# A change to a kernel

A Trainium2 kernel in raw Bass. Each change is traced through the code before it is run; then its result is given, and at the end why.

## The inputs

From the reference program:

~~~python
D_MODEL = 1024
BATCH = 1
SEQ = 256
DEPTH = 2
CTX_LEN = 256
GRID_W = 64
HEAD_DIM = 64
N_Q_HEADS = 4
N_KV_HEADS = 2
Q_PER_KV = N_Q_HEADS // N_KV_HEADS
Q_W = N_Q_HEADS * HEAD_DIM
KV_W = N_KV_HEADS * HEAD_DIM
FOURIER_GROUPS = 4
FOURIER_GROUP_W = 64
F_W = FOURIER_GROUPS * FOURIER_GROUP_W
N_BRANCH = 4
BRANCH_W = 256
IN_W = 3 * (Q_W + 2 * KV_W) + F_W + N_BRANCH * D_MODEL
Q_BLOCK = 128
WINDOW = 128
NA_KH_MAX = 8
NA_KW = 16
ROPE_THETA = 10000.0
N_EXPERTS = 16
EXPERT_FF = 1024
EC_CAPACITY = 2
N_MOD = 6
DN_ALPHA = (2 * DEPTH) ** 0.25
DN_BETA = (8 * DEPTH) ** -0.25
LN_EPS = 1e-6
RMS_EPS = 1e-6
NEG_INF = -1e30
DEEPNORM_ALPHA = (2 * DEPTH) ** 0.25
DEEPNORM_BETA = (8 * DEPTH) ** -0.25
LN_EPS_2 = 1e-5
CONV_CH = D_MODEL
CONV_WIDTH = 31
SSM_INNER = D_MODEL
SSM_HEAD_DIM = 64
SSM_HEADS = SSM_INNER // SSM_HEAD_DIM
SSM_GROUPS = 2
SSM_HPG = SSM_HEADS // SSM_GROUPS
SSM_STATE = 128
SSM_CONV = 4
SSM_CHUNK = 128
EVEN_MIX = CONV_CH + SSM_INNER
GLA_HEADS = 4
def setup_inputs(seed=0):
    out = dict(first_inputs(seed))
    for name, value in second_inputs(seed + 1).items():
        if name != "x":
            out[name + "_2"] = value
    return out
def setup_inputs(seed=0):
    import zlib
    import numpy as np
    out = dict(_drawn_inputs(seed))
    spreads = {}
    factors = {'ctx': 8.0,
     'c_ctx': 3.891,
     'b_mod': 8.0,
     'qk_gain': 8.0,
     'sink_logit': 64.0,
     'na_rpb': 8.0,
     'even_conv_b_2': 8.0,
     'even_conv_ln_g_2': 8.0,
     'even_conv_ln_b_2': 8.0,
     'even_ssm_conv_b_2': 8.0,
     'even_d_skip_2': 8.0,
     'even_ssm_norm_g_2': 8.0,
     'odd_b_gate_2': 5.736,
     'odd_head_norm_g_2': 25.251}
    for name, (base, spread) in spreads.items():
        noise = np.random.default_rng([zlib.crc32(name.encode()), seed]).standard_normal(out[name].shape)
        drawn = base * np.exp(spread * noise) if base else spread * noise
        out[name] = __import__('jax').numpy.asarray(drawn.astype(out[name].dtype))
    for name, factor in factors.items():
        out[name] = (out[name] * factor).astype(out[name].dtype)
    return out
~~~

## The kernel

This version passes the check below. Parts that the changes do not touch are left out, as marked.

~~~python
from contextlib import ExitStack
import numpy as np
import concourse.bass as bass
from concourse import mybir
F32 = mybir.dt.float32
U32 = mybir.dt.uint32
ALU = mybir.AluOpType
ACT = mybir.ActivationFunctionType
AX = mybir.AxisListType
P = 128
D = 1024
KT = D // P
S = 256
# ... lines 14 to 16 left out
RING = 8
# ... lines 18 to 27 left out
GLA_CHUNK, GLA_TAU = 64, 16.0
# ... lines 29 to 37 left out
    at, out = 0, {}
# ... lines 39 to 49 left out
CON, NCON = columns([
    ("ident", P), ("eps", 2), ("mean", P), ("near", 64), ("iota", CAP), ("chunked", P), ("carry", S),
# ... lines 52 to 59 left out
    used, last, places = {}, {}, []
# ... lines 61 to 64 left out
        last[s] = j
# ... lines 66 to 69 left out
def constants():
    out = np.zeros((P, NCON), np.float32)
    def put(name, value):
        at, width = CON[name]
        out[:, at:at + width] = np.asarray(value, np.float64).reshape(P, width)
    p = np.arange(P)
    put("ident", np.eye(P))
    put("eps", np.broadcast_to([EPS1, EPS2], (P, 2)))
# ... lines 78 to 86 left out
    same = (p[:, None] // 64 == p[None] // 64)
# ... lines 88 to 94 left out
    first = np.clip(p % 64 - 8, 0, 48)[:, None]
    kc = np.arange(64)[None]
    put("near", np.where((kc >= first) & (kc < first + 16), 0.0, NEG))
    put("causal", p[None] >= p[:, None])
    put("iota", np.broadcast_to(np.arange(CAP), (P, CAP)))
    put("chunked", (p[None] >= p[:, None]) & (p[:, None] // GLA_CHUNK == p[None] // GLA_CHUNK))
    put("carry", np.broadcast_to(t % GLA_CHUNK != 0, (P, S)))
# ... lines 102 to 141 left out
    tiles = w.transpose(0, 2, 1).reshape(DEPTH, 48, P, D)
# ... lines 143 to 147 left out
def vectors(i):
    out = np.zeros((P, NVEC), np.float32)
    def put(name, value):
        at, width = VEC[name]
        value = np.asarray(value).reshape(-1, width)
        out[:value.shape[0], at:at + width] = value
    tiles = lambda v: v.reshape(-1, P).T
# ... lines 155 to 164 left out
    put("sink", np.broadcast_to(i["sink_logit"].reshape(1, -1), (P, DEPTH * 4)))
# ... lines 166 to 180 left out
UNITS_TO_PARKED = DEPTH * (7 + 16 + 7 + E * EXPERT_UNITS) + 8 + 2 - E // 2 * EXPERT_UNITS + 7
class Count:
    def __init__(self, engine):
        self.engine, self.n, self.turn, self.per = engine, {}, None, {}
    def at(self, sem, more=1, less=0):
        self.skip(sem, more)
        value = self.n[sem.name] - less
        assert value > 0, sem.name
        per = self.per.get(sem.name, 0)
        return value if self.turn is None or not per else self.turn * per + value
# ... lines 191 to 196 left out
        self.count, self.times, self.per = count, times, {s.name: k for s, k in per}
# ... lines 198 to 201 left out
        c.turn, c.per = self.fori.__enter__(), self.per
# ... lines 203 to 210 left out
        c.turn, c.per = None, {}
        return done
def build(nc, ap, out):
    units = ap["units"]
    n_units = units.shape[0] - PARKED
    with ExitStack() as ctx:
        def sb(name, *shape):
            return ctx.enter_context(nc.sbuf_tensor(name, [P, *shape], F32))
        def sem(name):
            return ctx.enter_context(nc.semaphore(name))
# ... lines 221 to 226 left out
        small = sb("small", 1216)
# ... lines 228 to 230 left out
        ps = ctx.enter_context(nc.psum_tensor("ps", [P, 8, 512], F32))
# ... lines 232 to 249 left out
        ident, mean = C("ident"), C("mean")
# ... lines 251 to 264 left out
        bias = part(14848, 8, S)
# ... lines 266 to 304 left out
        sig = [part(19476, 2, S), part(19988, 2, S)]
        unit16 = part(20500, S, rows=16)
        xbc = part(9492, 12, S)
        mixin = part(12564, 2 * KT, S)
        xdt = part(16660, TB, D)
        cb = part(18708, 2, 384)
# ... lines 311 to 316 stand in the diff
        fold, leftover = t2[:, KT - 2:KT, :], small[:, 768:1024]
        mem = h[:, :, S:]
        xq, xk = part(0, KT, S), part(6400, KT, S)
        xp = [part(2048 + 512 * c, TB, S) for c in range(4)]
        xv = part(4352, TB, D)
        xpT = [part(8448 + 512 * c, TB, S) for c in range(4)]
# ... lines 323 to 336 left out
        rstd = small[:, 512:1024]
        wr = part(0, KT, 2, 32, of=small)
        beta = small[0:64, 1192:1193]
        turned_logits = part(20352, S, rows=64)
        tick = small[:, 1160:1192]
        es, nsink = small[:, 1140:1148], small[:, 1148:1156]
        mx, sums, rec = small[:, 1024:1032], small[:, 1032:1040], small[:, 1040:1048]
# ... lines 344 to 348 left out
        memory_loaded = sem("memory_loaded")
# ... lines 350 to 376 left out
        dve_to_pe = sem("operands_ready")
        dve_to_act = sem("arguments_ready")
        act_to_dve = sem("functions_ready")
        act_to_pe = sem("act_operands_ready")
        pe_to_dve = sem("sums_ready")
# ... lines 382 to 391 left out
        squares_summed = sem("squares_summed")
        scaled = sem("scaled")
        normed = sem("normed_by_scalar")
        tail_normed = sem("normed_by_vector")
        variances_ready = sem("variances_ready")
# ... lines 397 to 402 stand in the diff
        go_ready = sem("gla_normed")
        keys_kept = sem("memory_keys_kept")
        memory_exps = sem("memory_exps_ready")
        xo_ready = sem("memory_mix_kept")
        head_done = sem("head_done")
# ... lines 408 to 427 left out
        def _(sp):
# ... lines 429 to 442 left out
            first, gap = 2 * RING, UNITS_TO_PARKED + RING
# ... lines 444 to 451 left out
            whole = first + (gap - first) // RING * RING
            rounds(first, whole, 0)
# ... lines 454 to 517 left out
        def _(pe):
# ... lines 519 to 613 left out
            def modulation():
# ... lines 615 to 623 left out
                pe.wait_ge(dve_to_pe, at(dve_to_pe))
                for t in range(2):
                    for n in range(2):
                        last = nc.tensor.transpose(ps[:, g, t * UC + n * P:t * UC + (n + 1) * P],
                                                   mrow[n][:, t * P:(t + 1) * P], ident)
                last.then_inc(pe_to_dve, 1)
            pe.wait_ge(dve_to_pe, at(dve_to_pe))
# ... lines 631 to 644 left out
            def prepare(l, T):
# ... lines 646 to 677 left out
                pe.wait_ge(dve_to_pe, at(dve_to_pe))
# ... lines 679 to 689 left out
            def mix_branches(l, T):
# ... lines 691 to 723 left out
                def mix(i):
                    k, b, t = pairs[i]
                    n = i // 2
                    first = 0 if b < TB else TB
# ... lines 728 to 781 left out
            def layer(l):
# ... lines 783 to 824 left out
                pe.wait_ge(dve_to_pe, at(dve_to_pe))
# ... lines 826 to 831 left out
                pe.wait_ge(dve_to_pe, at(dve_to_pe))
# ... lines 833 to 848 left out
                pe.wait_ge(dve_to_pe, at(dve_to_pe))
# ... lines 850 to 854 left out
                pe.wait_ge(dve_to_pe, at(dve_to_pe))
                outputs = [(kt, st) for kt in range(KT) for st in range(ns)]
                def gather(bank, q, columns):
                    for j, (kt, st) in enumerate(outputs[2 * ns * q:2 * ns * (q + 1)]):
                        for b in range(TB):
                            last = nc.tensor.matmul(ps[:, bank, j * P:(j + 1) * P],
# ... lines 861 to 868 left out
                pe.wait_ge(dve_to_pe, at(dve_to_pe))
                for q in range(4):
                    if q == 3:
                        pe.wait_ge(values_staged, 3 * l + 3)
                    for b in range(nb):
                        last = nc.tensor.transpose(ps[:, 4 + q, b * P:(b + 1) * P], wpick[:, b, q * P:(q + 1) * P], ident)
# ... lines 875 to 882 left out
                def scatter(kt, bank, of, row):
                    for st in range(ns):
                        last = nc.tensor.matmul(ps[:, bank, st * S:(st + 1) * S], y4[of][:, st, kt * P:(kt + 1) * P],
                                                wsel[:, row, st * S:(st + 1) * S].rearrange("p a n -> p (a n)"),
# ... lines 887 to 889 left out
                def two_groups(turn):
                    def chunks(bank, lo, lhsT):
                        w = [unit() for _ in range(beside)]
                        for kt in range(KT):
                            for j in range(beside):
                                last = nc.tensor.matmul(ps[j * slots:(j + 1) * slots, bank, lo:lo + UC],
# ... lines 896 to 912 left out
                    for half in range(TWO_GROUPS):
                        for e4 in range(GROUP):
# ... lines 915 to 927 left out
                            for p in range(pairs):
                                pe.wait_ge(hidden_ready, at(hidden_ready))
                                for t in range(2):
                                    last = nc.tensor.transpose(ps[:, 0 if p else 4, t * P:(t + 1) * P],
                                                               hv[:, p, t * P:(t + 1) * P], ident)
# ... lines 933 to 1008 left out
            def memory_attention(l):
                first = state["product"]
                own, score, turn_ = [2 * ((first + i) % 4) for i in (0, -1)], 2 * ((first + 1) % 4), 2 * ((first + 2) % 4)
                def pair():
# ... lines 1013 to 1016 left out
                    return own[(n - first) % 2]
# ... lines 1018 to 1027 left out
                def scores(c):
                    pe.wait_ge(products_taken, first + c + 1)
# ... lines 1030 to 1039 left out
                def turn(c):
                    pe.wait_ge(dve_to_pe, at(dve_to_pe))
                    for kb in range(TB):
                        for b in range(TB):
                            last = nc.tensor.transpose(ps[:, turn_ + c % 2, kb * S + b * P:kb * S + (b + 1) * P],
                                                       xp[c][:, b, kb * P:(kb + 1) * P], ident)
                    last.then_inc(pe_to_act, 1)
                mixes = (own[1], own[1] + 1, score, score + 1)
                def mix(c):
                    pe.wait_ge(act_to_pe, at(act_to_pe))
                    bank = mixes[c]
                    for j in range(2):
                        for kb in range(TB):
                            last = nc.tensor.matmul(ps[:, bank, j * S:(j + 1) * S],
# ... lines 1054 to 1085 left out
            def even_mixer():
# ... lines 1087 to 1092 left out
                for c in range(4):
# ... lines 1094 to 1097 left out
                    if c == 1:
                        g = claim()
                        pe.wait_ge(dve_to_pe, at(dve_to_pe))
                        for n, rows in enumerate((dtv, acs)):
                            for b in range(TB):
                                last = nc.tensor.transpose(ps[:, g, (2 * n + b) * 16:(2 * n + b + 1) * 16],
                                                           rows[:, b * P:(b + 1) * P], ident[0:16, 0:16])
# ... lines 1105 to 1109 left out
                pe.wait_ge(dve_to_pe, at(dve_to_pe))
                for b in range(TB):
                    g = claim()
                    for n in range(2):
                        for j in range(4):
                            last = nc.tensor.transpose(ps[:, g + n, j * P:(j + 1) * P],
                                                       xbc[:, 4 * n + j, b * P:(b + 1) * P], ident)
                    last.then_inc(pe_to_dve, 1)
                bank = claim()
                for g in range(2):
                    nc.tensor.matmul(ps[:, bank + g, 0:S], xbc[:, 8 + g, 0:P], xbc[:, 10 + g, :], start=True, stop=True)
                    last = nc.tensor.matmul(ps[:, bank + g, S:S + P], xbc[:, 8 + g, P:S], xbc[:, 10 + g, P:S],
# ... lines 1122 to 1124 left out
                base = 2 * (state["product"] % 4)
                outs = [(base + 2 + i) % 8 for i in range(4)]
                total = [(base + 6 + i) % 8 for i in range(2)]
                def spread(p):
                    if p >= 2:
                        pe.wait_ge(decay_ready, p - 1)
# ... lines 1131 to 1138 stand in the diff
                    for kt in range(KT):
                        last = nc.tensor.matmul(ps[:, base + p % 2, 0:S], w[:, kt, p % 2 * P:(p % 2 + 1) * P], mem[:, kt, :],
                                                start=(kt == 0), stop=(kt == KT - 1))
                    last.then_inc(units_used if p % 2 else pe_to_act, 1)
                pe.wait_ge(memory_loaded, 16 * (DEPTH + 1))
                spread(0)
                for p in range(KT):
# ... lines 1146 to 1150 left out
                    pe.wait_ge(dve_to_pe, at(dve_to_pe))
                    if p >= 2:
                        pe.wait_ge(y_tile_kept, p - 1)
                    for b in range(TB):
                        for j in range(2):
                            n = 2 * p + j
                            last = nc.tensor.matmul(ps[j * HD:(j + 1) * HD, outs[2 + p % 2], b * P:S],
                                                    xdt[:, b, n * HD:(n + 1) * HD],
                                                    decay[p % 2][:, j, S * b:S + P * b],
                                                    start=(b == 0), stop=(b == TB - 1))
                    last.then_inc(head_done, 1)
                for g in range(2):
                    pe.wait_ge(act_to_pe, at(act_to_pe))
                    for j in range(4):
                        last = nc.tensor.matmul(ps[:, total[g], 0:S], mean, t2[:, 4 * g + j, :],
                                                start=(j == 0), stop=(j == 3))
                last.then_inc(pe_to_dve, 1)
                def out_half(c, q, arrived=None, middle=None):
                    w = unit()
                    for j in range(2):
                        for kt in range(KT):
                            if arrived and j == 0:
                                arrived(kt)
                            last = nc.tensor.matmul(ps[:, outs[c], j * S:(j + 1) * S], w[:, kt, j * P:(j + 1) * P],
# ... lines 1175 to 1190 left out
                for c in range(4):
                    if c == 1:
                        g = claim()
                        assert g == outs[0]
# ... lines 1195 to 1198 left out
            def odd_mixer():
# ... lines 1200 to 1207 left out
                pe.wait_ge(dve_to_pe, at(dve_to_pe))
# ... lines 1209 to 1224 left out
                pe.wait_ge(dve_to_pe, at(dve_to_pe))
                g = claim()
                for b in range(TB):
                    for hd in range(4):
                        last = nc.tensor.transpose(ps[:, g + b, hd * P:(hd + 1) * P], kend[:, hd, b * P:(b + 1) * P], ident)
# ... lines 1230 to 1238 left out
                pe.wait_ge(dve_to_pe, at(dve_to_pe))
# ... lines 1240 to 1249 left out
                pe.wait_ge(dve_to_pe, at(dve_to_pe))
# ... lines 1251 to 1285 left out
        def _(act):
            count = Count(act)
            at = count.at
            def link(instruction):
                instruction.then_inc(act_step, 1)
                act.wait_ge(act_step, at(act_step))
# ... lines 1292 to 1294 left out
            def inverse_roots(*tiles):
# ... lines 1296 to 1299 left out
                for x in tiles:
                    last = A(x, x, ACT.Exp, scale=-0.5)
                last.then_inc(inverses_ready, 1)
            def normalize(x, sq, n, tiles, gain, shift, eps, table=None):
# ... lines 1304 to 1309 left out
                link(A(rstd[:, 0:n], ps[:, g + 1, 0:n], ACT.Ln, bias=eps))
                A(rstd[:, 0:n], rstd[:, 0:n], ACT.Exp, scale=-0.5).then_inc(inverses_ready, 1)
                if table:
                    nc.scalar.preload_act_table_set(table)
                for kt in range(NORM_ACT):
                    if kt % 2 == 0:
                        act.wait_ge(scaled, at(scaled))
                    A(tiles[:, kt, 0:n], x[:, kt, 0:n], ACT.Identity, bias=shift[:, kt:kt + 1],
                      scale=gain[:, kt:kt + 1]).then_inc(normed, 1)
                count.skip(scaled, (KT - NORM_ACT) // 2)
                state["product"] += 1
            def shifted_normalize(x, sq, n, tiles, gain, shift, eps):
# ... lines 1322 to 1329 left out
                link(A(rstd[:, 0:n], rstd[:, 0:n], ACT.Ln, bias=eps))
                A(rstd[:, 0:n], rstd[:, 0:n], ACT.Exp, scale=-0.5).then_inc(inverses_ready, 1)
                for kt in range(NORM_ACT):
                    if kt % 2 == 0:
                        act.wait_ge(scaled, at(scaled))
                    A(tiles[:, kt, 0:n], x[:, kt, 0:n], ACT.Identity, bias=shift[:, kt:kt + 1],
                      scale=gain[:, kt:kt + 1]).then_inc(normed, 1)
# ... lines 1337 to 1340 left out
            act.wait_ge(dve_to_act, at(dve_to_act))
            A(cs[:, :, 0:2], V("c").rearrange("p (k s) -> p k s", s=2), ACT.Tanh, scale=0.5).then_inc(act_to_dve, 1)
            def load_quarter(q):
                act.dma_start(quarter[q % 2].rearrange("p k n -> p (k n)"), ap["quarters"][q]).then_inc(quarter_loaded[q % 2], 16)
            def load_bias(l):
                for hd in range(4):
                    for b in range(TB):
                        for r in range(2):
                            first = 3 - 2 * b - r
                            act.dma_start(bias[64 * r:64 * (r + 1), hd * TB + b, :].rearrange("p (r c) -> p r c", c=64),
                                          ap["neighbours"][l, hd, first:first + 4].rearrange("r p c -> p r c"))\
# ... lines 1352 to 1355 left out
            A(slots[:, 0:2, :], conditions[0], ACT.Tanh, scale=0.5).then_inc(conditions_turned, 1)
# ... lines 1357 to 1361 left out
            def mix_branches(l, T):
# ... lines 1363 to 1366 left out
                def exps(i):
# ... lines 1368 to 1372 left out
                    act.wait_ge(dve_to_act, at(dve_to_act))
                    for j in range(2):
                        last = A(prob[i % 2][:, j, lo:512], ps[:, sb_ + j, lo:512], ACT.Exp, scale=HD ** -0.5,
                                 bias=mx[:, q + j:q + j + 1], accum_out=sums[:, q + j:q + j + 1])
                    if k == 1:
                        last = A(es[:, q:q + 2], es[:, q:q + 2], ACT.Exp)
# ... lines 1379 to 1399 left out
                for chunk in range(16):
                    done = 16 * l + chunk
                    if l == 0:
                        for j in range(2):
# ... lines 1404 to 1412 left out
                            A(gate[:, j, 0:T], ps[:, gb + j, 0:T], ACT.Tanh, scale=0.5).then_inc(gate_kept, 1)
                            copies(i)
                    else:
# ... lines 1416 to 1419 left out
                        A(gate[:, :, 0:T], ps[:, gb:gb + 2, 0:T], ACT.Tanh, scale=0.5).then_inc(gate_kept, 2)
                        copies(chunk)
            def layer(l):
# ... lines 1423 to 1434 left out
                act.wait_ge(dve_to_act, at(dve_to_act))
# ... lines 1436 to 1440 left out
                for kind in range(2):
                    act.wait_ge(dve_to_act, at(dve_to_act))
# ... lines 1443 to 1459 left out
                act.wait_ge(dve_to_act, at(dve_to_act))
                A(logit[:, 0:nb, :], logit[:, 0:nb, :], ACT.Exp).then_inc(act_to_dve, 1)
# ... lines 1462 to 1471 left out
                for q in range(4):
                    count.skip(gathered, 1)
                    if q % 2:
                        act.wait_ge(gathered, at(gathered, 0))
                        for j, (kt, st) in enumerate(outputs[2 * ns * q:2 * ns * (q + 1)]):
                            last = A(xs[:, kt, 0:GROUP, st * CAP:(st + 1) * CAP],
                                     ps[:, q, j * P:(j + 1) * P].rearrange("p (e n) -> p e n", n=CAP), ACT.Identity,
                                     scale=mod[:, l * 48 + 32 + kt, st:st + 1], bias=mod[:, l * 48 + 24 + kt, st:st + 1])
# ... lines 1480 to 1485 left out
                def two_groups():
                    for e8 in range(TWO_GROUPS * GROUP):
# ... lines 1488 to 1492 left out
                        for p in range(pairs):
                            act.wait_ge(units_used, at(units_used, beside))
                            A(sg[:, p, :], ps[:, p if pairs > 1 else e4 % 2, 0:UC], ACT.Tanh, scale=0.5)\
# ... lines 1496 to 1523 left out
            def memory_attention(l):
# ... lines 1525 to 1527 left out
                def exps(c):
                    act.wait_ge(dve_to_act, at(dve_to_act))
                    for b in range(TB):
                        last = A(xp[c][:, b, :], ps[:, score + c % 2, b * S:(b + 1) * S], ACT.Exp, scale=1.0 / 16,
                                 bias=mx[:, 2 * c + b:2 * c + b + 1], accum_out=sums[:, 2 * c + b:2 * c + b + 1])
# ... lines 1533 to 1544 left out
            def even_mixer():
                load_log_exp()
                A(nega, V("a_log")[0:16, :], ACT.Exp)
                act.wait_ge(dve_to_act, at(dve_to_act))
                A(dtc, dts, ACT.Exp, scale=-1.0).then_inc(act_to_dve, 1)
                act.wait_ge(dve_to_act, at(dve_to_act))
                A(dts, acs, ACT.Ln).then_inc(act_to_dve, 1)
                nc.scalar.preload_act_table_set("exp_and_others")
                state["product"] += 1
                def gates(use, g):
                    if use >= 2:
                        act.wait_ge(sig_taken, use - 1)
                    A(sig[use % 2], ps[:, g:g + 2, 0:S], ACT.Tanh, scale=0.5).then_inc(act_to_dve, 1)
# ... lines 1558 to 1574 left out
                    act.wait_ge(units_used, at(units_used))
                    gates(4 + c, 2 * (state["product"] % 4))
                    state["product"] += 1
                state["product"] += TB + 1
                key_bank = 2 * (state["product"] % 4)
                load_log_exp()
# ... lines 1581 to 1589 stand in the diff
                        act.wait_ge(pe_to_act, at(pe_to_act))
                    A(xk[:, p, :], ps[:, (key_bank + p % 2) % 8, 0:S], ACT.Copy).then_inc(keys_kept, 1)
                    if p == 5:
                        squares(0)
                squares(1)
                inverse_roots(small[:, 0:512])
# ... lines 1596 to 1604 left out
            def odd_mixer():
                load_log_exp()
                act.wait_ge(dve_to_act, at(dve_to_act))
                link(A(en, en, ACT.Exp, scale=-1.0))
                A(en, en, ACT.Ln, bias=1.0).then_inc(act_to_dve, 1)
                act.wait_ge(dve_to_act, at(dve_to_act))
                A(qt, eb, ACT.Exp, scale=1.0 / GLA_TAU)
                A(ktl, eb, ACT.Exp, scale=-1.0 / GLA_TAU)
                A(kend, gmid, ACT.Exp, scale=1.0 / GLA_TAU)
                A(gend, eb.rearrange("p h (c n) -> p h c n", n=GLA_CHUNK)[:, :, :, GLA_CHUNK - 1], ACT.Exp,
                  scale=1.0 / GLA_TAU).then_inc(act_to_dve, 1)
# ... lines 1616 to 1618 left out
                def gates(c):
# ... lines 1620 to 1625 left out
                    A(gmid[:, c % 2 * 2:c % 2 * 2 + 2, :], ps[:, g:g + 2, 0:S], ACT.Tanh, scale=0.5).then_inc(act_to_dve, 1)
                for c in range(3):
                    gates(c)
                for q in range(2):
                    act.wait_ge(dve_to_act, at(dve_to_act))
# ... lines 1631 to 1634 left out
                inverse_roots(small[:, 0:1024])
# ... lines 1636 to 1649 left out
        def _(dve):
            count = Count(dve)
            at = count.at
            def link(instruction):
                instruction.then_inc(dve_step, 1)
                dve.wait_ge(dve_step, at(dve_step))
            v = nc.vector
            state = {"product": 0, "mark": 0, "norm": 0}
# ... lines 1658 to 1662 left out
            def taken(instruction, n=1):
                instruction.then_inc(products_taken, n)
            def wide(x, shape, axis=1):
                return x.unsqueeze(axis).broadcast_to(shape)
            def normalize(x, n, tiles, gain, shift):
# ... lines 1668 to 1678 left out
                taken(mark())
# ... lines 1680 to 1683 left out
            def shifted_normalize(x, sq, n, folded, rest, residual, less_shift, tiles, gain, shift):
# ... lines 1685 to 1711 left out
                def scale(c):
# ... lines 1713 to 1720 left out
                scale(0)
                less_rest(2).then_inc(dve_step, 1)
                scale(1)
                less_rest(3).then_inc(dve_step, 1)
                for c in (2, 3):
                    dve.wait_ge(dve_step, at(dve_step))
                    scale(c)
                state["norm"] += 1
                taken(mark())
# ... lines 1730 to 1750 left out
            def mark():
                state["mark"] = (state["mark"] + 1) % 32
                return v.tensor_copy(tick[:, state["mark"]:state["mark"] + 1], ident[:, 0:1])
            def settle():
                link(mark())
            dve.wait_ge(vectors_loaded, 32)
            v.memset(cs, 0.0).then_inc(dve_to_act, 1)
# ... lines 1758 to 1760 left out
            v.tensor_scalar(cs[:, :, 0:2], cs[:, :, 0:2], 0.5, None, ALU.mult).then_inc(dve_to_pe, 1)
            def modulation(n):
# ... lines 1763 to 1765 left out
                taken(v.tensor_copy(mrow[1], ps[:, g + 1, 0:UC]))
                mark().then_inc(dve_to_pe, 1)
# ... lines 1768 to 1770 left out
                taken(mark())
# ... lines 1772 to 1800 left out
            def modulation_tiles(n, merges=0):
                for j in range(modulated_tiles["n"], min(modulated_tiles["n"] + n, MOD_TILES)):
                    to = 16 + j
                    scale = 0.25 if to % 48 // KT in (2, 5) else 0.5
# ... lines 1805 to 1807 left out
                    if j < MOD_BOTH:
# ... lines 1809 to 1812 left out
                        v.tensor_tensor_reduce(modulated_tiles["unread"], tile, modulated_tiles["from"][:, 1, :], scale,
                                               V("b_mod")[:, to:to + 1], ALU.mult, ALU.add, mod[:, to, 1:2])\
                            .then_inc(unread_written, 1)
                    v.tensor_tensor_reduce(tile, tile, modulated_tiles["from"][:, 0, :], scale,
# ... lines 1817 to 1819 left out
            def conditions_through():
                dve.wait_ge(conditions_turned, 1)
                link(v.scalar_tensor_tensor(conditions[0], slots[:, 0:2, :], 1.0, conditions[0], ALU.add, ALU.mult))
                mark().then_inc(conditions_ready, 1)
            v.memset(mx[:, 1:2], 0.0).then_inc(y_kept, 1)
            def keys_and_values(kind):
# ... lines 1826 to 1830 left out
                taken(v.tensor_copy(val[:, :, kind * P:(kind + 1) * P],
# ... lines 1832 to 1838 left out
            def prepare(l, T):
# ... lines 1840 to 1844 left out
                taken(v.tensor_copy(qk[:, 0:2, 0:T], ps[:, g:g + 2, 0:T]))
# ... lines 1846 to 1849 left out
                mark().then_inc(dve_to_act, 1)
                beside(1)
                g = product()
                taken(v.tensor_copy(four[:, :, 0:T], ps[:, g:g + 2, 0:T]))
                if l == 0:
                    state["product"] += 2
                    taken(mark(), 2)
                beside(2)
                g = product()
                taken(v.tensor_copy(qk[:, 4:6, 0:T], ps[:, g:g + 2, 0:T]))
# ... lines 1860 to 1864 left out
                mark().then_inc(variances_ready, 1)
# ... lines 1866 to 1870 left out
                last.then_inc(dve_to_act, 1)
                beside(3)
                keys_and_values(1)
                mark().then_inc(dve_to_act, 1)
# ... lines 1875 to 1879 left out
                mark().then_inc(dve_to_pe, 1)
# ... lines 1881 to 1897 left out
            def mix_branches(l, T):
# ... lines 1899 to 1904 left out
                    modulated_tiles["from"], modulated_tiles["unread"] = conditions[1], unread[1]
                def softmax(i):
# ... lines 1907 to 1924 left out
                    last.then_inc(dve_to_act, 1)
# ... lines 1926 to 1973 left out
            def layer(l):
# ... lines 1975 to 1988 left out
                for st in range(ns):
                    v.tensor_tensor(wr[:, :, st, 0:E], V("w_router")[:, l * KT * E:(l + 1) * KT * E]
                                    .rearrange("p (k e) -> p k e", e=E),
                                    mod[:, l * 48 + 32:l * 48 + 40, st:st + 1].broadcast_to([P, KT, E]), ALU.mult)
# ... lines 1993 to 1996 left out
                def residual(c):
# ... lines 1998 to 2006 left out
                    taken(mark())
# ... lines 2008 to 2018 left out
                v.tensor_scalar(turned_logits[0:32 * ns, :], ps[0:32 * ns, 0, 0:S], beta[0:32 * ns, :], None, ALU.add)\
                    .then_inc(dve_to_pe, 1)
# ... lines 2021 to 2025 left out
                v.tensor_tensor(lg, lp, wide(peak, [P, TB, ns, E], 3), ALU.subtract).then_inc(dve_to_act, 1)
# ... lines 2027 to 2029 left out
                v.tensor_tensor(aff[:, :, 0:ns, :], lg, wide(rec[:, 0:nb].rearrange("p (b s) -> p b s", s=ns),
                                                             [P, TB, ns, E], 3), ALU.mult).then_inc(dve_to_pe, 1)
# ... lines 2032 to 2044 left out
                v.tensor_scalar(rc, rc, -1.0, None, ALU.add).then_inc(dve_to_pe, 1)
# ... lines 2046 to 2055 left out
                pick_experts(0, GROUP).then_inc(dve_to_pe, 1)
# ... lines 2057 to 2060 left out
                def keep_gathered(bank, q, lo):
                    dve.wait_ge(gathered, at(gathered))
                    for j, (kt, st) in enumerate(outputs[2 * ns * q:2 * ns * (q + 1)]):
                        last = v.tensor_scalar(xs[:, kt, lo:lo + GROUP, st * CAP:(st + 1) * CAP],
                                               ps[:, bank, j * P:(j + 1) * P].rearrange("p (e n) -> p e n", n=CAP),
# ... lines 2066 to 2075 left out
                last.then_inc(dve_to_pe, 1)
# ... lines 2077 to 2090 left out
                def add(kt, bank):
                    dve.wait_ge(scattered, at(scattered))
                    for st in range(ns):
                        cols = slice(st * S, (st + 1) * S)
                        last = v.scalar_tensor_tensor(acc[:, kt, cols], ps[:, bank, cols],
# ... lines 2096 to 2130 left out
                for kt in range(KT):
                    add(kt, last_banks[l][kt % 4])
                    if kt % 2:
                        mark().then_inc(residual_ready, 1)
# ... lines 2135 to 2150 left out
            def residual_norm(n, units_each=1):
                def residual(c):
                    g = product(units_each)
                    add_product(c, ps[:, g:g + 2, 0:S])
                    taken(mark())
                latent_norm(n, residual)
            def memory_attention(l):
                def keep_values(c):
                    g = product()
                    taken(v.tensor_copy(xv[:, :, c * UC:(c + 1) * UC], ps[:, g:g + 2, 0:S]))
                if l:
                    for c in range(1, 2):
                        g = product()
                        taken(v.tensor_copy(xk[:, 2 * c:2 * c + 2, :], ps[:, g:g + 2, 0:S]))
# ... lines 2165 to 2167 left out
                first = state["product"]
                own, score, turn_ = [2 * ((first + i) % 4) for i in (0, -1)], 2 * ((first + 1) % 4), 2 * ((first + 2) % 4)
                def pair():
                    product()
                    return own[(state["product"] - 1 - first) % 2]
                def keep_query(c):
                    g = pair()
                    taken(v.tensor_copy(xq[:, 2 * c:2 * c + 2, :], ps[:, g:g + 2, 0:S]))
                def softmax(c):
# ... lines 2177 to 2180 left out
                    v.tensor_scalar(mx[:, two], mx[:, two], -1.0 / 16, None, ALU.mult).then_inc(dve_to_act, 1)
                    dve.wait_ge(memory_exps, 4 * l + c + 1)
                    link(v.reciprocal(rec[:, two], sums[:, two]))
                    v.tensor_tensor(xp[c], xp[c], wide(rec[:, two], [P, TB, S], 2), ALU.mult).then_inc(dve_to_pe, 1)
# ... lines 2185 to 2193 left out
                for c in range(4):
                    dve.wait_ge(pe_to_dve, at(pe_to_dve))
                    bank = mixes[c]
                    v.tensor_copy(xo[:, 2 * c:2 * c + 2, :], ps[:, bank, :].rearrange("p (a n) -> p a n", n=S))\
                        .then_inc(xo_ready, 1)
                residual_norm(3 * l + 1)
            def mlp(l):
                norm_done()
                with count.loop(2, [(units_used, 8), (dve_step, 8)]) as turn:
                    for c in range(8):
                        g = product()
                        r = relu2[:, bass.ds(turn * 16 + 2 * c, 2), :]
                        taken(v.tensor_scalar(r, ps[:, g:g + 2, 0:S], 0.0, None, ALU.max))
# ... lines 2207 to 2210 left out
            def even_mixer():
# ... lines 2212 to 2215 left out
                taken(v.tensor_scalar(dtv, ps[0:16, g, 0:S], V("dt_bias")[0:16, :], None, ALU.add))
                settle()
                link(v.tensor_scalar(dts, dtv, -1.0, None, ALU.mult))
                v.tensor_tensor(dts, dtv, dts, ALU.max).then_inc(dve_to_act, 1)
                dve.wait_ge(act_to_dve, at(act_to_dve))
                v.tensor_scalar(acs, dtc, 1.0, None, ALU.add).then_inc(dve_to_act, 1)
                dve.wait_ge(act_to_dve, at(act_to_dve))
                link(v.tensor_scalar(acs, acs, -1.0, None, ALU.add))
                link(v.tensor_scalar(unit16, acs, 0.0, None, ALU.is_equal))
                link(v.tensor_tensor(acs, acs, unit16, ALU.add))
                link(v.tensor_tensor(dts, dts, unit16, ALU.add))
                link(v.reciprocal(acs, acs))
                link(v.tensor_tensor(dts, dts, acs, ALU.mult))
                link(v.tensor_tensor(dts, dts, dtc, ALU.mult))
# ... lines 2230 to 2236 stand in the diff
                    for c, w in steps[:n]:
                        for t in (2 * c, 2 * c + 1):
                            src, k = cpad[:, t, w:w + S], conv_w[:, t * CONV_W + w:t * CONV_W + w + 1]
                            if w == 0:
                                ins = v.tensor_scalar(conv[:, t, :], src, k, conv_b[:, t:t + 1], ALU.mult, ALU.add)
# ... lines 2242 to 2248 left out
                for c in range(4):
# ... lines 2250 to 2253 left out
                                           ALU.add, ALU.mult).then_inc(products_taken, 2)
                    settle()
                    mark().then_inc(sig_taken, 1)
                    convolve((15, 14, 15, 8)[c])
                    if c == 1:
# ... lines 2259 to 2265 stand in the diff
                    return v.scalar_tensor_tensor(pair, xsig[:, 2 * c:2 * c + 2, :], 1.0, pair, ALU.add, ALU.mult)
                for c in range(6):
                    count.skip(units_used, 1)
                    state["product"] += 1
                    dve.wait_ge(products_taken, state["product"])
# ... lines 2271 to 2280 left out
                    mark().then_inc(xbc_convolved, 1)
# ... lines 2282 to 2284 left out
                silu(5).then_inc(dve_to_pe, 1)
                for c in range(4):
                    g = product()
                    dve.wait_ge(act_to_dve, at(act_to_dve))
                    taken(v.scalar_tensor_tensor(zed[:, 2 * c:2 * c + 2, :], sig[c % 2], 1.0, ps[:, g:g + 2, 0:S],
                                                 ALU.add, ALU.mult))
                    settle()
                    mark().then_inc(sig_taken, 1)
                    if c < 3:
                        convolve(7)
                for b in range(TB):
                    g = product(0)
                    dve.wait_ge(pe_to_dve, at(pe_to_dve))
                    taken(v.tensor_tensor(xdt[:, b, :].rearrange("p (h n) -> p h n", n=HD),
                                          ps[:, g:g + 2, :].rearrange("p a (h n) -> p (a h) n", n=HD),
                                          wide(dtT[:, b * 16:(b + 1) * 16], [P, 16, HD], 2), ALU.mult))
                g = product(0)
                dve.wait_ge(pe_to_dve, at(pe_to_dve))
                for lo in (0, S):
                    v.tensor_tensor(cb[:, :, lo:lo + P], ps[:, g:g + 2, lo:lo + P], wide(C("causal"), [P, 2, P]), ALU.mult)
                taken(v.tensor_copy(cb[:, :, P:S], ps[:, g:g + 2, P:S]))
                settle()
# ... lines 2307 to 2323 stand in the diff
                    v.scalar_tensor_tensor(y, xbc[:, p, :], V("d_skip")[:, p:p + 1], ps[:, outs[2 + p % 2], 0:S],
                                           ALU.mult, ALU.add).then_inc(y_tile_kept, 1)
                    dve.wait_ge(y_tile_kept, p + 1)
                    return v.scalar_tensor_tensor(y, y, 0.5, zed[:, p, :], ALU.mult, ALU.mult)
# ... lines 2328 to 2340 stand in the diff
                            last.then_inc(dve_to_act, 1)
                    convolve(3)
                gate_pair(KT - 1).then_inc(dve_to_act, 1)
                convolve(4)
                dve.wait_ge(pe_to_dve, at(pe_to_dve))
                r2 = small[:, 0:512].rearrange("p (g n) -> p g n", g=2)
                for q in range(2):
                    last = v.tensor_scalar(r2[:, q, :], ps[:, (total + q) % 8, 0:S], D / 512.0, EPS2, ALU.mult, ALU.add)
# ... lines 2349 to 2357 left out
                mark().then_inc(residual_ready, KT // 2)
# ... lines 2359 to 2365 left out
                def residual(c):
                    dve.wait_ge(units_used, at(units_used))
                    add_product(c, ps[:, outs[c], :].rearrange("p (a n) -> p a n", n=S))
                latent_norm(0, residual)
            def odd_mixer():
# ... lines 2371 to 2373 left out
                v.tensor_copy(low, ps[0:16, g, 0:S]).then_inc(dve_to_pe, 1)
                taken(mark())
                def keep(to):
                    g = product()
                    taken(v.tensor_copy(to, ps[:, g:g + 2, 0:S]))
# ... lines 2379 to 2383 left out
                taken(mark())
                link(v.tensor_scalar(en, logg, -1.0, None, ALU.mult))
                v.tensor_tensor(en, logg, en, ALU.max).then_inc(dve_to_act, 1)
# ... lines 2387 to 2393 left out
                for hd in range(4):
                    x = eb[:, hd, :].rearrange("p (c n) -> p c n", n=GLA_CHUNK)
                    last = v.tensor_tensor(gmid[:, hd, :].rearrange("p (c n) -> p c n", n=GLA_CHUNK),
                                           x[:, :, GLA_CHUNK - 1:].broadcast_to([P, 4, GLA_CHUNK]), x, ALU.subtract)
                last.then_inc(dve_to_act, 1)
# ... lines 2399 to 2404 left out
                v.tensor_tensor(kend, kend, gk, ALU.mult).then_inc(dve_to_pe, 1)
# ... lines 2406 to 2409 left out
                taken(v.tensor_copy(kendT, ps[:, g:g + 2, :].rearrange("p b (h n) -> p (b h) n", n=P)))
# ... lines 2411 to 2414 left out
                v.copy_predicated(att[:, 4:8, :], masked, ps[:, g + 1, :].rearrange("p (h n) -> p h n", n=P))\
                    .then_inc(dve_to_pe, 1)
                taken(mark())
                for c in range(2, 4):
                    keep(gv[:, :, c * UC:(c + 1) * UC])
                def keep_gate(c):
                    g = product()
                    dve.wait_ge(act_to_dve, at(act_to_dve))
                    taken(v.scalar_tensor_tensor(gout[:, 2 * c:2 * c + 2, :], gmid[:, c % 2 * 2:c % 2 * 2 + 2, :], 1.0,
                                                 ps[:, g:g + 2, 0:S], ALU.add, ALU.mult))
                    mark().then_inc(sig_taken, 1)
                for c in range(3):
# ... lines 2427 to 2435 left out
                    if c == 2:
                        ins.then_inc(dve_to_pe, 1)
                    taken(mark())
                    settle()
                    keep_gate(c)
                for q in range(2):
                    g = product(0)
                    dve.wait_ge(pe_to_dve, at(pe_to_dve))
                    taken(v.tensor_copy(go[:, 4 * q:4 * q + 4, :], ps[:, g:g + 2, :].rearrange("p a (b n) -> p (a b) n", n=S)))
                    mark().then_inc(dve_to_act, 1)
# ... lines 2446 to 2448 left out
                r4 = small[:, 0:1024].rearrange("p (h n) -> p h n", h=4)
                v.tensor_scalar(r4, ps[:, g:g + 2, :].rearrange("p a (b n) -> p (a b) n", n=S), float(D) / S, EPS2,
                                ALU.mult, ALU.add).then_inc(variances_ready, 1)
                taken(mark())
# ... lines 2453 to 2491 left out
~~~

## The check

Each version is built for the chip and then run in the instruction-level simulator with its race detector on. The run must end, and the outputs must be finite and agree with the reference within bounds. A version can fail by a data race, a semaphore race, a deadlock, NaN or inf, wrong values, a read of memory that it has not written, or a refusal by the build. The simulator fills memory that was never written with NaN and refuses most reads of bytes that still belong to an earlier tile.

## Change 1, to the kernel above

~~~diff
--- before.py
+++ after.py
@@ -311,6 +311,7 @@
         decay = [part(0, 2, 384, of=uflat(u)), part(768, 2, 384, of=uflat(u))]
         dtv, acs = small[0:16, 768:1024], small[0:16, 256:512]
         dts, dtc = small[0:16, 512:768], small[0:16, 0:256]
+        acs_rows = [acs, small[32:48, 256:512]]
         dtT, acsT = small[:, 1056:1088], small[:, 1088:1120]
         nega = small[0:16, 1120:1121]
         t1, t2 = part(0, KT, S, of=uflat(u)), part(KT * S, KT, S, of=uflat(u))
@@ -397,6 +398,7 @@
         inverses_ready = sem("inverses_ready")
         decay_ready = sem("decay_ready")
         sig_taken = sem("gates_taken")
+        decays_spread = sem("decays_spread")
         xbc_convolved = sem("xbc_convolved")
         ssm_normed = sem("ssm_normed")
         conv_ready = sem("conv_ready")
@@ -1131,8 +1133,9 @@
                     for j in range(2):
                         n = 2 * p + j
                         last = nc.tensor.matmul(ps[:, outs[p % 2], j * S:(j + 1) * S],
-                                                ident[0:16, n:n + 1].broadcast_to([16, P]), acs, start=True, stop=True)
-                    last.then_inc(pe_to_dve, 1)
+                                                ident[32 * j:32 * j + 16, 32 * j + n:32 * j + n + 1].broadcast_to([16, P]),
+                                                acs_rows[j], start=True, stop=True)
+                    last.then_inc(decays_spread, 1)
                 def key_tile(p, w):
                     if p >= 2:
                         pe.wait_ge(keys_kept, p - 1)
@@ -1581,9 +1584,24 @@
                 def squares(q):
                     act.wait_ge(dve_to_act, at(dve_to_act))
                     A(t2[:, 4 * q:4 * q + 4, :], mixin[:, KT + 4 * q:KT + 4 * q + 4, :], ACT.Square).then_inc(act_to_pe, 1)
+                first = key_bank + 2
+                act.wait_ge(dve_to_act, at(dve_to_act))
+                def exponents(p):
+                    act.wait_ge(decays_spread, p + 1)
+                    if p >= 2:
+                        act.wait_ge(head_done, p - 1)
+                    bank = (first + p % 2) % 8
+                    for j in range(2):
+                        n = 2 * p + j
+                        A(decay[p % 2][:, j, 0:S], ps[:, bank, j * S:(j + 1) * S], ACT.Relu, scale=-1.0, bias=acsT[:, n:n + 1])
+                        last = A(decay[p % 2][:, j, S:384], ps[:, bank, j * S + P:(j + 1) * S], ACT.Relu, scale=-1.0,
+                                 bias=acsT[:, 16 + n:17 + n])
+                    link(last)
+                    A(decay[p % 2], decay[p % 2], ACT.Exp, scale=-1.0).then_inc(decay_ready, 1)
+                exponents(0)
                 for p in range(KT):
-                    act.wait_ge(dve_to_act, at(dve_to_act))
-                    A(decay[p % 2], decay[p % 2], ACT.Exp).then_inc(decay_ready, 1)
+                    if p + 1 < KT:
+                        exponents(p + 1)
                     if p % 2:
                         act.wait_ge(units_used, at(units_used))
                     else:
@@ -2230,7 +2248,8 @@
                 link(v.scalar_tensor_tensor(dtv, dtv, 0.0, dts, ALU.max, ALU.add))
                 link(v.tensor_scalar(dtc, dtv, nega, -1.0, ALU.mult, ALU.mult))
                 link(v.memset(dts, 1.0))
-                v.tensor_tensor_scan(acs, dts, dtc, 0.0, ALU.mult, ALU.add).then_inc(dve_to_pe, 1)
+                link(v.tensor_tensor_scan(acs, dts, dtc, 0.0, ALU.mult, ALU.add))
+                v.tensor_copy(acs_rows[1], acs).then_inc(dve_to_pe, 1)
                 conv_b, conv_w = V("conv_b"), V("conv_w")
                 steps = [(c, w) for c in range(KT // 2) for w in range(CONV_W)]
                 def convolve(n):
@@ -2259,7 +2278,7 @@
                         g = product(0)
                         dve.wait_ge(pe_to_dve, at(pe_to_dve))
                         v.tensor_copy(dtT, ps[:, g, 0:32])
-                        taken(v.tensor_scalar(acsT, ps[:, g, 32:64], -1.0, None, ALU.mult))
+                        taken(v.tensor_copy(acsT, ps[:, g, 32:64]))
                 def silu(c):
                     pair = xbc[:, 2 * c:2 * c + 2, :]
                     dve.wait_ge(act_to_dve, at(act_to_dve))
@@ -2307,17 +2326,6 @@
                 base = 2 * (state["product"] % 4)
                 outs = [(base + 2 + i) % 8 for i in range(4)]
                 total = (base + 6) % 8
-                def exponents(p):
-                    dve.wait_ge(pe_to_dve, at(pe_to_dve))
-                    if p >= 2:
-                        dve.wait_ge(head_done, p - 1)
-                    for j in range(2):
-                        n = 2 * p + j
-                        row = ps[:, outs[p % 2], j * S:(j + 1) * S]
-                        v.tensor_scalar(decay[p % 2][:, j, 0:S], row, acsT[:, n:n + 1], 0.0, ALU.add, ALU.min)
-                        last = v.tensor_scalar(decay[p % 2][:, j, S:384], row[:, P:S], acsT[:, 16 + n:17 + n], 0.0,
-                                               ALU.add, ALU.min)
-                    last.then_inc(dve_to_act, 1)
                 def gate_pair(p):
                     dve.wait_ge(head_done, p + 1)
                     y = mixin[:, KT + p, :]
@@ -2328,13 +2336,11 @@
                 for c in range(3):
                     dve.wait_ge(values_stored[c], 16 * DEPTH)
                 dve.wait_ge(keys_stored, 16 * sum(hosted))
-                exponents(0)
+                mark().then_inc(dve_to_act, 1)
                 for p in range(KT):
                     dve.wait_ge(decay_ready, p + 1)
                     v.tensor_tensor(decay[p % 2], decay[p % 2], wide(cb[:, p // 4, :], [P, 2, 384]), ALU.mult)\
                         .then_inc(dve_to_pe, 1)
-                    if p + 1 < KT:
-                        exponents(p + 1)
                     if p:
                         last = gate_pair(p - 1)
                         if p == 4:
~~~

### Trace

1. The hunks in order.
 - Views: `acs_rows` adds `small[32:48, 256:512]` beside `acs` at `small[0:16, 256:512]`.
 - Semaphores: adds `decays_spread`.
 - PE `spread`: the j=1 matmul takes `ident[32:48, 32+n]` and `acs_rows[1]`. The increment moves from `pe_to_dve` to `decays_spread`. The output is still bank `outs[p % 2]`, columns `j*S:(j+1)*S`.
 - ACT: new `first`, one `dve_to_act` wait and an `exponents(p)` that reads banks `(first + p % 2) % 8` and writes `decay[p % 2]`. The loop calls `exponents(p + 1)`.
 - DVE scan: the scan is linked, then copied to `acs_rows[1]`, and that copy increments `dve_to_pe`.
 - DVE `acsT`: holds plus acs instead of minus acs.
 - DVE `exponents` is removed, with its `pe_to_dve` and `head_done` waits and its eight `dve_to_act` increments.
 - DVE loop: one `mark().then_inc(dve_to_act, 1)` replaces `exponents(0)`, and later calls disappear.

2. Is the second copy present and placed rightly? `link(v.tensor_tensor_scan(acs, ...))` waits for the scan. `v.tensor_copy(acs_rows[1], acs)` then writes rows 32 to 47, and its completion raises `dve_to_pe`. PE meets that value before the c == 1 transposes, hence before `spread(0)`. The copy has one SBUF input at quadrant 0 and its output at quadrant 1, so it is not the two-input case that can hang. `acs` itself finished before the copy started, so one increment covers both. Closed by the link.

3. Do the new PE operands select the right head? For p=0, j=1: n=1, stationary `ident[32:48, 33:34]`, which is 1 only at row 33, local row 1. The moving row is `acs_rows[1]` local row 1, head 1. For p=3, j=1: n=7, column 39, local row 7. For p=7, j=1: n=15, column 47, local row 15. Both operands start at partition 32, a legal row tile. The values are right.

4. Does the old arithmetic survive? Before: min(row - col, 0), then Exp. Now: `ACT.Relu` with `scale=-1.0, bias=acsT` gives max(col - row, 0), and `Exp, scale=-1.0` gives the same exponential. `acsT[:, n]` serves block b=0 and `acsT[:, 16 + n]` serves b=1, with columns `j*S + P:(j+1)*S` into `decay[..., S:384]`, which is 128 wide. Relu belongs to every table set by the Trainium skill's ScalarE page, so the log/exp set has it. Any other reader of `acsT` would lie in omitted lines; none is printed.

5. Do ACT's banks match PE's? ACT: `key_bank = 2 * (product % 4)`, and `first = key_bank + 2`. PE: `outs[p % 2] = (base + 2 + p % 2) % 8`. With base 6: outs[0]=0, outs[1]=1; ACT reads (8)%8=0 and 9%8=1. Key tiles use banks 6 and 7, head sums 2 and 3. These agree, given that `key_bank` is already the bank from which the passing copy reads the keys written at `base + p % 2`.

6. Are the bank and decay reuses ordered? `spread(2)` waits `decay_ready >= 1`, raised by the Exp of exponents(0), which follows the linked Relus reading that bank. `spread(7)` waits 6, raised by exponents(5). `exponents(2)` waits `head_done >= 1`, so the head matmul p=0 has read `decay[0]`; DVE's multiply of p=0 precedes that matmul. `exponents(7)` waits 6, head matmul p=5. DVE's multiply p waits `decay_ready >= p + 1`. Each of these semaphores has one printed incrementer. Closed.

7. Do the shared counters stay balanced? `pe_to_dve` loses eight increments in `spread` and eight waits in DVE `exponents`. `dve_to_act` loses eight on each side and gains one on each side: the mark, and ACT's wait before `exponents(0)`. The two later increments, the p == 4 one and `gate_pair(KT - 1)`, still meet `squares(0)` and `squares(1)`. The mark also follows the settle after `acsT`, and the waits that free the stores. Balanced.

8. Can ACT and PE lock? At p=0 ACT runs exponents(0), then exponents(1), which needs spread(1) with no decay wait. At p=3, exponents(4) needs spread(4) (decay_ready 3, from exponents(2)) and head_done 3 (head p=2, needing DVE's multiply 2). Neither depends on key copy 3. At p=5 ACT does exponents(6), copies key 5, then runs squares(0), whose increment is DVE's p=4 body. At p=7 there is no further exponents call. The order inside PE's iteration, lines 1146 to 1150, is omitted, but `key_tile(p)` needs only keys_kept p - 1, and exponents(p+1) does not precede key copy p - 2. No cycle appears.

9. Can the two matmuls of one `spread` clash with each other? The first reads partitions 0 to 15, row group 0. The second reads partitions 32 to 47, row group 1. Both span all 128 columns and write all 128 partitions. For p=0 with base 6, j=0 writes bank 0 columns 0 to 255 and j=1 writes bank 0 columns 256 to 511. Nothing stands between them in the j loop: no wait, and only the last carries an increment. The same occurs for p=7 in bank 1.
 The Trainium skill's TensorE page states that matmuls on different row groups run concurrently, starting about 4 ns apart. Its PSUM page states that different row tiles may not access the same bank at once, that software must order them, and that such writes into one bank and quadrant raise a collision at four or more fp32 columns. Here each matmul has 256 columns in all four quadrants.
 Could queue order close it? In-order start and end do not prevent overlap in between. The earlier code had both matmuls on rows 0 to 15, one row group, so this pair was not of different tiles. The disjoint columns do not help, since the collision is by bank. This suspicion stays open as a fault.

10. Could `start=True` on j=1 spoil j=0's result? It clears bits over the bank, not data, and j=0 needs no further accumulation. Values alone would be right; the fault of step 9 is a conflict of access.

11. Is `small[32:48, 256:512]` overwritten before the last spread? The first printed later writer is `r2 = small[:, 0:512]`, written after `pe_to_dve` from the total sums, which PE issues after all spreads and heads. Closed.

12. Weighing: steps 2 to 8, 10 and 11 close. Step 9 does not: from `spread(0)` onward, two unordered matmuls of row groups 0 and 1 write one PSUM bank. Every one of the eight spreads has it. The forecast is a PSUM bank conflict at the first spread, before any value is compared. The remaining doubt is whether the check's race detector models two writes of TensorE itself.

Verdict before the run: it fails with a data race (chance of passing: 27 in 100).

### Result

The version failed with a data race.

~~~text
PsumBankConflict: PSUM bank conflict (core 0): PE WRITE(ps) and the earlier PE WRITE(ps) both use PSUM bank 6, partitions 0-31, and nothing orders them: the earlier instruction is PE instruction #5971 and engine PE is only synchronized with PE instructions through #5970. PSUM collision: two Tensor Engine matmuls from different row tiles (stationary operands at SBUF partitions 0 and 32, tiling mode 32x128) write the same PSUM bank quadrant (partitions 0-127 and 0-127) without ordering. The PE array runs different row tiles of one tiling mode concurrently; on trn2 this is NRT error 1004 (PSUM_COLLISION) at 4 or more fp32 columns per matmul and silently wrong sums at 1-2 columns.
Prior Instruction I-6841 :  PE Matmult wait:S[memory_loaded]>=48 out=[dt.float32@ps_set+3072:[[4096, 128], [1, 256]]] in=[dt.float32@small_set+256:[[1216, 16], [1, 256]], dt.float32@con_set:[[3298, 16], [0, 128]]] start_tensor_calc=True stop_tensor_calc=True tile_size=(32, 128) tile_position=(0, 0) 
Current Instruction I-6842 :  PE Matmult out=[dt.float32@ps_set+3328:[[4096, 128], [1, 256]]] in=[dt.float32@small_set+39168:[[1216, 16], [1, 256]], dt.float32@con_set+105569:[[3298, 16], [0, 128]]] start_tensor_calc=True stop_tensor_calc=True tile_size=(32, 128) tile_position=(32, 0)  update:S[decays_spread]++1
~~~

## Trying a fix

Step 9 found this fault. The message's bank 6 is `outs[0]` (base 4); I-6841 is j=0 at SBUF partition 0, I-6842 is j=1 at partition 32. Unless a wait or an explicit drain orders them, the two matmuls of one `spread`, which share a bank, need a single row tile; the tile should follow `p % 2`, as the bank does.

~~~diff
--- before.py
+++ after.py
@@ -1134,6 +1134,7 @@
                         n = 2 * p + j
                         last = nc.tensor.matmul(ps[:, outs[p % 2], j * S:(j + 1) * S],
-                                                ident[32 * j:32 * j + 16, 32 * j + n:32 * j + n + 1].broadcast_to([16, P]),
-                                                acs_rows[j], start=True, stop=True)
+                                                ident[32 * (p % 2):32 * (p % 2) + 16,
+                                                      32 * (p % 2) + n:32 * (p % 2) + n + 1].broadcast_to([16, P]),
+                                                acs_rows[p % 2], start=True, stop=True)
                     last.then_inc(decays_spread, 1)
                 def key_tile(p, w):
~~~

Both matmuls of one spread now share a row tile: even p uses tile 0 in `outs[0]`, odd p tile 32 in `outs[1]`. Neighbouring spreads differ in tile and bank. `ident` still selects head n, at column 47 at most. No count or space changes. The remaining risk is a hidden fault in the moved ACT work, such as an omitted reader of `acsT` or of small rows 32 to 47; steps 2 to 8 and 11 make it modest. Chance of passing: 82 in 100.

The patched version passed the check.

The run confirms that the version passes once `p % 2` picks both row tile and bank; the patched version was not run on a chip. The patch cures the fault: both matmuls of a spread share a row tile, with no wait added. It gives up the possible overlap of those two, but keeps the second row copy for odd p. The forecast's remark on left-out readers of `acsT` stays a guess.

## Why change 1 failed

The deciding rule is in the Trainium skill's PSUM page: different row tiles may not write one bank quadrant at the same time, and software must order them. Before the change both matmuls took `ident[0:16, ...]` and `acs`, a single row tile, which protected the shared bank. A chip would be harmed too: the page measured error 1004 at four or more fp32 columns. This kernel on a chip was not run.

The trace in hindsight. The forecast was right, and by the true cause: step 9 decided it. Its bank numbers rest on a guess. "For p=0 with base 6, j=0 writes bank 0" is false for this program: `base` is 4, and p=7 uses bank 7, where step 9 has "bank 1". Step 5's "Key tiles use banks 6 and 7, head sums 2 and 3" uses the same base; the values are 4 and 5, then 0 and 1. The ACT and PE agreement it argues is unaffected.

Steps 4 and 8 partly rested on left-out lines. The result settles step 12's doubt: the detector does check two PE writes. The patched version keeps the copied rows, sign change and counter moves of steps 2, 4 and 7, and passes in the simulator.

To carry over. When a change moves one of two matmuls of one tiling mode to operands at another 32-partition start, check that no quadrant of a PSUM bank is written by both, or that a wait or an explicit drain orders them; disjoint columns of one bank do not suffice.
